# A change to a kernel

A Trainium2 kernel in Tile. Each change is traced through the code before it is run; then its result is given, and at the end why.

## The inputs

From the reference program:

~~~python
D_MODEL = 2048
BATCH = 1
SEQ = 256
DEPTH = 2
GRID_W = 64
CTX_LEN = 256
GLA_HEADS = 4
GLA_DK = 256
GLA_DV = 256
GLA_KEY_W = GLA_HEADS * GLA_DK
GLA_VAL_W = GLA_HEADS * GLA_DV
GLA_GATE_RANK = 16
GLA_TAU = 16.0
GLA_CHUNK = 64
CONV_W = D_MODEL // 2
CONV_K = 3
POOL_W = D_MODEL
POOL_WINDOWS = (2, 4, 8, 16)
POOL_GROUP = POOL_W // len(POOL_WINDOWS)
E_SIZES = (GLA_KEY_W, GLA_VAL_W, GLA_GATE_RANK, GLA_GATE_RANK, GLA_KEY_W, GLA_VAL_W,
           CONV_W, CONV_W, CONV_W, CONV_W)
E_IN = sum(E_SIZES)
E_STATE_COLS = GLA_KEY_W + GLA_VAL_W + 2 * GLA_GATE_RANK
E_MIX = GLA_VAL_W + CONV_W
O_IN = 2 * POOL_W
LN_EPS = 1e-5
kernel_name = 'hybrid_gla_shortconv_pool_deepnorm_prefix'
_drawn_inputs = setup_inputs
def setup_inputs(seed: int = 0) -> dict:
    key = jax.random.key(seed)
    ks = jax.random.split(key, 20)
    ne = (DEPTH + 1) // 2
    no = DEPTH // 2
    beta = (8.0 * DEPTH) ** -0.25
    def nrm(k, shape, s):
        return jax.random.normal(k, shape, jnp.float32) * s
    return {
        'x': nrm(ks[0], (BATCH, SEQ, D_MODEL), 1.0),
        'c': nrm(ks[1], (BATCH, D_MODEL), 1.0),
        'ctx': nrm(ks[2], (BATCH, CTX_LEN, D_MODEL), 1.0),
        'c_ctx': nrm(ks[3], (D_MODEL,), 1.0),
        'w_ada': nrm(ks[4], (DEPTH, D_MODEL, 3 * D_MODEL), 0.5 * D_MODEL ** -0.5),
        'b_ada': nrm(ks[5], (DEPTH, 3 * D_MODEL), 0.02),
        'ln_g': 1.0 + nrm(ks[6], (DEPTH, D_MODEL), 0.02),
        'ln_b': nrm(ks[7], (DEPTH, D_MODEL), 0.02),
        'w_in_e': nrm(ks[8], (ne, D_MODEL, E_IN), D_MODEL ** -0.5),
        'w_gate_f': nrm(ks[9], (ne, GLA_GATE_RANK, GLA_KEY_W), GLA_GATE_RANK ** -0.5),
        'b_gate_f': nrm(ks[10], (ne, GLA_KEY_W), 0.1),
        'w_gate_b': nrm(ks[11], (ne, GLA_GATE_RANK, GLA_KEY_W), GLA_GATE_RANK ** -0.5),
        'b_gate_b': nrm(ks[12], (ne, GLA_KEY_W), 0.1),
        'gla_norm_w': 1.0 + nrm(ks[13], (ne, GLA_DV), 0.02),
        'conv_w': nrm(ks[14], (ne, CONV_K, CONV_W), CONV_K ** -0.5),
        'w_out_e': nrm(ks[15], (ne, E_MIX, D_MODEL), beta * E_MIX ** -0.5),
        'w_in_o': nrm(ks[16], (no, D_MODEL, O_IN), D_MODEL ** -0.5),
        'w_pool': nrm(ks[17], (no, len(POOL_WINDOWS), POOL_GROUP, POOL_GROUP), POOL_GROUP ** -0.5),
        'pool_scale': 1.0 + nrm(ks[18], (no, POOL_W), 0.02),
        'w_out_o': nrm(ks[19], (no, POOL_W, D_MODEL), beta * POOL_W ** -0.5),
    }
def setup_inputs(seed=0):
    import zlib
    import numpy as np
    out = dict(_drawn_inputs(seed))
    spreads = {}
    factors = {'ctx': 6.51,
     'c_ctx': 8.0,
     'b_ada': 6.833,
     'w_gate_f': 8.0,
     'b_gate_f': 8.0,
     'w_gate_b': 8.0,
     'b_gate_b': 8.0,
     'gla_norm_w': 48.163,
     'pool_scale': 49.293}
    for name, (base, spread) in spreads.items():
        noise = np.random.default_rng([zlib.crc32(name.encode()), seed]).standard_normal(out[name].shape)
        drawn = base * np.exp(spread * noise) if base else spread * noise
        out[name] = jnp.asarray(drawn.astype(out[name].dtype))
    for name, factor in factors.items():
        out[name] = (out[name] * factor).astype(out[name].dtype)
    return out
~~~

## The kernel

This version passes the check below. Parts that the changes do not touch are left out, as marked.

~~~python
import math
from contextlib import ExitStack, contextmanager
import concourse.bass as bass
import concourse.tile as tile
from concourse import mybir
from concourse.masks import make_identity
from concourse._compat import with_exitstack
F32 = mybir.dt.float32
F32R = mybir.dt.float32r
I32 = mybir.dt.int32
AF = mybir.ActivationFunctionType
ALU = mybir.AluOpType
AX = mybir.AxisListType
PSUM = bass.MemoryType.PSUM
P = 128
D = 2048
KT = D // P
SEQ = 256
NSLOT = 31
TAU = 16.0
EPS = 1e-5
ALPHA = math.sqrt(2.0)
ADA_V = 3
ADA_SLOT = None
ADA_PE = ((), ())
HALVES = True
UF_ACT = 1
KRAW = False
GW_AT = 12
ADA_0 = {}
ADA_ORDER = "cgh"
ADA_O = 1
ADA_PRIO = 0
ADA_C = 0.8
ADA_X = 0.4
ADA_1 = 0.55
LA_LOAD = 2
FILLS = {2: [(0, 0, 2)], 4: [(0, 2, 2)], 6: [(0, 4, 2)], 8: [(0, 6, 2)]}
FILL_PRIO = 0
SPLIT_PRIO = 300
SPLIT_PRIO0 = 0
XC_PRIO = 0
SPLIT_0 = 2
ADA_ENG = ("v", "v", "v", "v")
WIDE_E = 2
WIDE_1 = (2, 3)
PRE_1 = 2
LN_PRIO = 400
WIDE_O = 2
B_V = 4500
B_X = 3000
LA_SPLIT = 1
JG = 4
STAGES = (1, 1, 2, 2, 2, 2, 2, 2, 2)
@with_exitstack
def kernel_body(
    ctx: ExitStack,
    tc: tile.TileContext,
    x: bass.AP,
    c: bass.AP,
    ctx_in: bass.AP,
    c_ctx: bass.AP,
    w_ada: bass.AP,
    b_ada: bass.AP,
    ln_g: bass.AP,
    ln_b: bass.AP,
    w_in_e: bass.AP,
    w_gate_f: bass.AP,
    b_gate_f: bass.AP,
    w_gate_b: bass.AP,
    b_gate_b: bass.AP,
    gla_norm_w: bass.AP,
    conv_w: bass.AP,
    w_out_e: bass.AP,
    w_in_o: bass.AP,
    w_pool: bass.AP,
    pool_scale: bass.AP,
    w_out_o: bass.AP,
    out: bass.AP,
):
    nc = tc.nc
    names = {}
    def nm(s):
        names[s] = names.get(s, 0) + 1
        return f"{s}_{names[s]}"
    cpool = ctx.enter_context(tc.tile_pool(name="cpool", bufs=1))
    wraw = ctx.enter_context(tc.tile_pool(name="wraw", bufs=4))
    whp = ctx.enter_context(tc.tile_pool(name="whp", bufs=4))
    wlp = ctx.enter_context(tc.tile_pool(name="wlp", bufs=4))
    s4p = ctx.enter_context(tc.tile_pool(name="s4p", bufs=NSLOT))
    accp = ctx.enter_context(tc.tile_pool(name="accp", bufs=4, space=PSUM))
    mpp = ctx.enter_context(tc.tile_pool(name="mpp", bufs=4, space=PSUM))
    @contextmanager
    def prio(offset):
        old = tc.cur_priority
        tc.cur_priority = max(0, old + offset)
        start = tc.cur_priority
        yield
        tc.cur_priority = old + tc.cur_priority - start
    def const(shape, dt, name):
        return cpool.tile(shape, dt, tag=name, name=name)
    def slot(shape, dt=F32, name="s"):
        return s4p.tile(shape, dt, tag="s4", name=nm(name))
    def mp(shape, name="mp"):
        return mpp.tile(shape, F32, tag="mp", name=nm(name))
    def acc_bank(name="acc"):
        return accp.tile([P, 512], F32, tag="acc", name=nm(name))
    def raw_tile(shape, name="raw"):
        return wraw.tile(shape, F32, tag="raw", name=nm(name))
    smp = ctx.enter_context(tc.tile_pool(name="smp", bufs=2))
    def small(shape, name):
        return smp.tile(shape, F32, tag=name, name=nm(name))
    x0, cx0, o0 = x[0], ctx_in[0], out[0]
    ident = const([P, P], F32, "ident")
    make_identity(nc, ident)
    def load_unit(src, k0, nk, n0, nw=512):
        small_ = KRAW and nk * nw <= 1024
        r = slot([P, nk, nw], F32, "kraw") if small_ else raw_tile([P, nk, nw])
        nc.sync.dma_start(
            r, src[k0 * P : (k0 + nk) * P, n0 : n0 + nw].rearrange("(k p) n -> p k n", p=P)
        )
        return r
    def split_unit(r, nk, wide=False):
        parts = []
        for j in range(0, nk, 2):
            w = min(2, nk - j)
            if wide:
                h, l = slot([P, w, 512], F32R, "swh"), slot([P, w, 512], F32R, "swl")
            else:
                h = whp.tile([P, w, 512], F32R, tag="wh", name=nm("wh"))
                l = wlp.tile([P, w, 512], F32R, tag="wl", name=nm("wl"))
            nc.scalar.copy(h, r[:, j : j + w, :])
            nc.vector.tensor_tensor(out=l, in0=r[:, j : j + w, :], in1=h.bitcast(F32), op=ALU.subtract)
            for i in range(w):
                parts.append((h[:, i, :], l[:, i, :]))
        return parts
    specs = []
    wide = set()
    n0_done = [False]
    wst = {"l": 0, "s": 0, "u": 0}
    wraws, wparts = {}, {}
    def w_ahead(nl, ns):
        top = len(specs)
        while wst["s"] < min(top, wst["u"] + ns):
            w_load(wst["s"] + 1)
            i = wst["s"]
            with prio(-SPLIT_PRIO if n0_done[0] else -SPLIT_PRIO0):
                wparts[i] = split_unit(wraws.pop(i), specs[i][2], i in wide)
            wst["s"] = i + 1
        w_load(min(top, wst["u"] + nl))
    def w_load(n):
        while wst["l"] < n:
            i = wst["l"]
            wraws[i] = load_unit(*specs[i])
            wst["l"] = i + 1
    def w_next(spec, nl=None, ns=None):
        i = wst["u"]
        assert specs[i][1:] == spec[1:], (specs[i], spec)
        w_ahead(1 + (LA_LOAD if nl is None else nl), 1 + (LA_SPLIT if ns is None else ns))
        wst["u"] = i + 1
        return wparts.pop(i)
    def mm3(acc, u, w, start, stop):
        (uh, ul), (wh, wl) = u, w
        nc.tensor.matmul(out=acc, lhsT=uh, rhs=wh, start=start, stop=False)
        nc.tensor.matmul(out=acc, lhsT=uh, rhs=wl, start=False, stop=False)
        nc.tensor.matmul(out=acc, lhsT=ul, rhs=wh, start=False, stop=stop)
    rows0 = slot([32, P], F32, "rows0")
    rows1 = slot([96, P], F32, "rows1")
    rows2 = slot([26, P], F32, "rows2")
    crow = slot([32, P], F32, "crow")
    def as_rows(ap1d):
        return ap1d.rearrange("(k p) -> k p", p=P)
    nc.sync.dma_start(crow[0:16, :], as_rows(c[0]))
    nc.scalar.dma_start(crow[16:32, :], as_rows(c_ctx))
    xcs = {}
    def load_xc(k0, n, q=nc.sync):
        w, n0 = n * P, k0 * P
        with prio(-XC_PRIO):
            xc = slot([P, 4, w], F32, "xc")
            q.dma_start(xc[:, 0:2, :], x0[:, n0 : n0 + w].rearrange("(t p) n -> p t n", p=P))
            q.dma_start(xc[:, 2:4, :], cx0[:, n0 : n0 + w].rearrange("(t p) n -> p t n", p=P))
        return xc
    nc.scalar.dma_start(rows0, as_rows(b_ada[0, 0 : 2 * D]))
    xcs[0] = load_xc(0, STAGES[0], nc.scalar)
    nc.gpsimd.dma_start(rows1[0:32, :], as_rows(b_ada[1, 0 : 2 * D]))
    nc.gpsimd.dma_start(rows1[32:48, :], as_rows(ln_g[0]))
    nc.gpsimd.dma_start(rows1[48:64, :], as_rows(ln_b[0]))
    nc.gpsimd.dma_start(rows1[64:72, :], as_rows(b_gate_f[0]))
    nc.gpsimd.dma_start(rows1[72:80, :], as_rows(b_gate_b[0]))
    nc.gpsimd.dma_start(rows1[80:88, :], as_rows(conv_w[0, 0]))
    nc.gpsimd.dma_start(rows1[88:96, :], as_rows(conv_w[0, 1]))
    nc.gpsimd.dma_start(rows2[0:8, :], as_rows(conv_w[0, 2]))
    nc.gpsimd.dma_start(rows2[8:24, :], as_rows(pool_scale[0]))
    nc.gpsimd.dma_start(rows2[24:26, :], as_rows(gla_norm_w[0]))
    sel4 = const([P, 4], F32, "sel4")
    nc.vector.tensor_reduce(out=sel4, in_=ident.rearrange("p (g v) -> p v g", g=4)[:, 0:4, :], axis=AX.X, op=ALU.add)
    sil = const([P, KT, 34], F32, "sil")
    nc.vector.memset(sil, 0.0)
    pc = mp([P, 32], "pc")
    nc.tensor.transpose(out=pc, in_=crow, identity=ident[:32, :32])
    nc.scalar.activation(sil[:, :, 2:4], pc.rearrange("p (v k) -> p k v", v=2), AF.Silu)
    colT = const([P, 154], F32, "colT")
    nbg = const([P, 16], F32, "nbg")
    bT = [colT[:, 0:32], colT[:, 32:64]]
    lngT, lnbT = colT[:, 64:80], colT[:, 80:96]
    bgT = [colT[:, 96:104], colT[:, 104:112]]
    pscT, gwT = colT[:, 136:152], colT[:, 152:154]
    cwT = [colT[:, 112:120], colT[:, 120:128], colT[:, 128:136]]
    def cols_0():
        pc0 = mp([P, 32], "pc0")
        nc.tensor.transpose(out=pc0, in_=rows0, identity=ident[:32, :32])
        nc.vector.tensor_copy(colT[:, 0:32], pc0)
    def cols_1():
        pc1 = mp([P, 122], "pc1")
        nc.tensor.transpose(out=pc1[:, 0:96], in_=rows1, identity=ident[:96, :96])
        nc.tensor.transpose(out=pc1[:, 96:122], in_=rows2, identity=ident[:26, :26])
        nc.vector.tensor_copy(colT[:, 32:154], pc1)
        nc.vector.tensor_scalar(out=nbg, in0=colT[:, 96:112], scalar1=-1.0, scalar2=None, op0=ALU.mult)
    wr_acc = slot([P, 1024], F32, "wr_acc")
    wr = wr_acc[:, 0:512].rearrange("p (k n) -> p k n", n=32)
    r_acc = wr_acc[:, 512:1024]
    nc.gpsimd.dma_start(wr, w_in_e[0][:, D : D + 32].rearrange("(k p) n -> p k n", p=P))
    def mod_rows(k0, n):
        nw = n * P
        ps = mp([P, nw], "ada")
        nk = 2048 // nw
        for half, c0 in ((0, D + k0 * P), (1, k0 * P)):
            for kk in range(0, KT, nk):
                r = load_unit(w_ada[0], kk, nk, c0, nw)
                for j in range(nk):
                    kt = kk + j
                    g = kt % 4
                    nc.tensor.matmul(
                        out=ps[32 * g : 32 * g + 32, :], lhsT=sil[:, kt, 2 - 2 * half : 34 - 2 * half], rhs=r[:, j, :],
                        start=half == 0 and kt < 4, stop=half == 1 and kt >= KT - 4,
                    )
        return ps
    arow_ins = []
    def to_cols(ps, nw):
        n = nw // P
        a = small([P, 512], "arow")
        arow_ins.append(nc.scalar.copy(a[:, :nw], ps))
        pt = mp([P, n, 4], "adaT")
        for q in range(n):
            nc.tensor.matmul(out=pt[:, q, :], lhsT=a[:, q * P : (q + 1) * P], rhs=sel4, start=True, stop=True)
        return pt
    def add_bias(dst, pt, bias, one):
        if one:
            nc.vector.scalar_tensor_tensor(out=dst, in0=pt, scalar=1.0, in1=bias, op0=ALU.add, op1=ALU.add)
        else:
            nc.vector.tensor_tensor(out=dst, in0=pt, in1=bias, op=ALU.add)
    modT = const([P, KT, 4], F32, "modT")
    scT, shT = modT[:, :, 0:2], modT[:, :, 2:4]
    uxh, uxl, uch, ucl = [], [], [], []
    for q in range(4):
        uxh.append(slot([P, 4, SEQ], F32R, "uxh"))
        uxl.append(slot([P, 4, SEQ], F32R, "uxl"))
        uch.append(slot([P, 4, SEQ], F32R, "uch"))
        ucl.append(slot([P, 4, SEQ], F32R, "ucl"))
    def utile(m, kt):
        hs, ls = (uxh, uxl) if m < 2 else (uch, ucl)
        s = slice((m % 2) * P, (m % 2) * P + P)
        return hs[kt // 4][:, kt % 4, s], ls[kt // 4][:, kt % 4, s]
    knat = [slot([P, 1024], F32, "knat") for _ in range(4)]
    W_E, W_P, W_OE, W_OO, W_O = w_in_e[0], w_pool[0], w_out_e[0], w_out_o[0], w_in_o[0]
    k0 = 0
    for n in STAGES:
        for nb in range(2):
            specs.append((W_E, k0, n, nb * 512))
        k0 += n
        for nb, kt, nk in FILLS.get(k0, ()):
            specs.append((W_E, kt, nk, 1024 + nb * 512))
            wide.add(len(specs) - 1)
    def block(src, n0, quads=range(4)):
        for q in quads:
            specs.append((src, 4 * q, 4, n0))
    OE_ORDER = [(0, (0, 2, 3)), (1, (0, 2, 3)), (0, (1,)), (1, (1,)), (2, (0, 1, 2, 3)), (3, (0, 1, 2, 3))]
    OO_ORDER = [(nb, (0, 1, 2, 3)) for nb in range(4)]
    def widen(n):
        wide.update(range(len(specs) - n, len(specs)))
    filled = [[kt + j for f in FILLS.values() for nb, kt, nk in f if nb == n for j in range(nk)] for n in range(2)]
    V_Q = [[q for q in range(4) if 4 * q not in filled[n]] for n in range(2)]
    for nb in range(2):
        block(W_E, 1024 + nb * 512, V_Q[nb])
    for nb in range(2):
        block(W_E, 2080 + nb * 512)
    for nb in range(2):
        block(W_E, 3104 + nb * 512)
    for i in range(2):
        for n0 in (5152, 6176, 7200, 4128):
            block(W_E, n0 + i * 512)
    for nb, qs in OE_ORDER:
        block(W_OE, nb * 512, qs)
    widen(WIDE_E)
    ODD = ("g0", "x0", "x1", "p0", "x2", "p1", "x3", "p2", "g1", "p3", "g2", "g3")
    for s in ODD:
        g = int(s[1])
        if s == "g0":
            wide.update(len(specs) + i for i in WIDE_1)
        if s[0] == "p":
            block(W_P[g], 0, (0,))
# ... lines 302 to 307 left out
    def stage_u(k0, n):
        w, n0 = n * P, k0 * P
        xc = xcs.pop(k0, None)
        if xc is None:
            xc = load_xc(k0, n)
        xs, cs = xc[:, 0:2, :], xc[:, 2:4, :]
        ps = mod_rows(k0, n)
        if k0 == 0:
            cols_0()
        if k0 == 4:
            cols_1()
        if k0 == GW_AT:
            gate_weights()
        pt = to_cols(ps, w)
        ks = slice(k0, k0 + n)
        add_bias(scT[:, ks, :], pt[:, :, 0:2], bT[0][:, 16 + k0 : 16 + k0 + n].unsqueeze(2).to_broadcast([P, n, 2]), True)
        add_bias(shT[:, ks, :], pt[:, :, 2:4], bT[0][:, ks].unsqueeze(2).to_broadcast([P, n, 2]), False)
        for j in range(n):
            kt = k0 + j
            if kt % 2 == 0:
                quad_u.append(slot([P, 2, 512], F32, "u"))
            u = quad_u[-1]
            px = mp([P, 512], "px")
            for t in range(2):
                nc.tensor.transpose(out=px[:, t * P : (t + 1) * P], in_=xs[:, t, j * P : (j + 1) * P], identity=ident)
                nc.tensor.transpose(out=px[:, 256 + t * P : 256 + (t + 1) * P], in_=cs[:, t, j * P : (j + 1) * P], identity=ident)
            ux, uc = u[:, kt % 2, 0:256], u[:, kt % 2, 256:512]
            nc.scalar.activation(ux, px[:, 0:256], AF.Identity, bias=shT[:, kt, 0:1], scale=scT[:, kt, 0:1])
            nc.vector.tensor_scalar(
                out=uc, in0=px[:, 256:512], scalar1=scT[:, kt, 1:2], scalar2=shT[:, kt, 1:2], op0=ALU.mult, op1=ALU.add
            )
            q, i = kt // 4, kt % 4
            nc.scalar.copy(uxh[q][:, i, :], ux)
            nc.scalar.copy(uch[q][:, i, :], uc)
            nc.vector.tensor_tensor(out=uxl[q][:, i, :], in0=ux, in1=uxh[q][:, i, :].bitcast(F32), op=ALU.subtract)
            nc.vector.tensor_tensor(out=ucl[q][:, i, :], in0=uc, in1=uch[q][:, i, :].bitcast(F32), op=ALU.subtract)
            if i == 3:
                pr = mp([P, 512], "pr")
                for g in range(4):
                    kk = kt - 3 + g
                    nc.tensor.matmul(
                        out=pr[32 * g : 32 * g + 32, :], lhsT=wr[:, kk, :], rhs=quad_u[kk // 2][:, kk % 2, :],
                        start=True, stop=True,
                    )
                if q == 0:
                    nc.vector.tensor_copy(r_acc, pr)
                else:
                    nc.vector.tensor_tensor(out=r_acc, in0=pr, in1=r_acc, op=ALU.add)
    def stage_k(k0, n):
        for nb in range(2):
            parts = w_next((W_E, k0, n, nb * 512), 0, 0)
            for m in range(4):
                acc = acc_bank("kacc")
                for j in range(n):
                    mm3(acc, utile(m, k0 + j), parts[j], j == 0, j == n - 1)
                dst = knat[m][:, nb * 512 : (nb + 1) * 512]
                if k0 == 0:
                    nc.scalar.copy(dst, acc)
                else:
                    nc.vector.tensor_tensor(out=dst, in0=acc, in1=dst, op=ALU.add)
    wps = []
    def gate_weights():
        for d, wg in enumerate((w_gate_f, w_gate_b)):
            w0 = slot([96, 1024], F32, "wg")
            nc.vector.memset(w0, 0.0)
            for b in range(3):
                nc.scalar.dma_start(w0[32 * b + 16 * d : 32 * b + 16 * d + 16, :], wg[0])
            wp = slot([96, 1024], F32R, "wp")
            nc.scalar.copy(wp, w0)
            nc.vector.tensor_tensor(out=wp[32:64, :], in0=w0[32:64, :], in1=wp[32:64, :].bitcast(F32), op=ALU.subtract)
            wps.append(wp)
    vnat = []
    def v_fill(nb, kt, nk):
        parts = w_next((W_E, kt, nk, 1024 + nb * 512), 0, 0)
        if not vnat:
            vnat.extend(slot([P, 1024], F32, "vnat") for _ in range(4))
        with prio(FILL_PRIO):
            for m in range(4):
                acc = acc_bank("vfill")
                for j in range(nk):
                    mm3(acc, utile(m, kt + j), parts[j], j == 0, j == nk - 1)
                dst = vnat[m][:, nb * 512 : (nb + 1) * 512]
                if kt == filled[nb][0]:
                    nc.scalar.copy(dst, acc)
                else:
                    nc.vector.tensor_tensor(out=dst, in0=acc, in1=dst, op=ALU.add)
    ones = const([P, P], F32, "ones")
    nc.vector.memset(ones, 1.0)
    scT1 = const([P, KT], F32, "scT1")
    shT1 = const([P, KT], F32, "shT1")
    ada_credit = [0.0, 0.0]
    def ENG(names):
        return names and [{"v": nc.vector, "g": nc.gpsimd}[n] for n in names]
    ada_bg = []
    def pump_ada(n):
        while n > 0 and ada_bg:
            try:
                next(ada_bg[0])
                n -= 1
            except StopIteration:
                ada_bg.pop(0)
    def ada_unit(layer, k0, n0):
        if not ADA_SLOT:
            r = load_unit(w_ada[layer], k0, 4, n0)
            return [r[:, j, :] for j in range(4)]
        q = {"s": nc.sync, "g": nc.gpsimd}[ADA_SLOT]
        parts = []
        for k in (k0, k0 + 2):
            r = slot([P, 2, 512], F32, "araw")
            q.dma_start(r, w_ada[layer][k * P : (k + 2) * P, n0 : n0 + 512].rearrange("(k p) n -> p k n", p=P))
            parts += [r[:, 0, :], r[:, 1, :]]
        return parts
    def ada_acc_gen(layer, n0, hold):
        ps = mp([P, 512], "adl")
        for k0 in range(0, KT, 4):
            r = ada_unit(layer, k0, n0)
            for j in range(4):
                nc.tensor.matmul(
                    out=ps[32 * j : 32 * j + 32, :], lhsT=sil[:, k0 + j, 2:34], rhs=r[j],
                    start=k0 == 0, stop=k0 == KT - 4)
            if k0 < KT - 4:
                yield
        hold.append(ps)
        yield
    gt_done = {}
    def ada_rows_gen(layer, dst, engs):
        for nb in range(4):
            if nb % 2 == 0:
                dst.append(slot([P, 2, 512], F32, "gt"))
            g = dst[nb // 2][:, nb % 2, :]
            n0 = 2 * D + nb * 512
            nc.gpsimd.dma_start(g, b_ada[layer : layer + 1, n0 : n0 + 512].to_broadcast([P, 512]))
            a = small([P, 512], "aacc1")
            for k0 in range(0, KT, 4):
                ada_accum(ada_unit(layer, k0, n0), k0, a, engs)
                if k0 == KT - 4:
                    yield
                    pb = mp([P, 512], "gtb")
                    nc.tensor.matmul(out=pb, lhsT=ones, rhs=a, start=True, stop=True)
                    nc.vector.tensor_tensor(out=g, in0=pb, in1=g, op=ALU.add)
                    gt_done.setdefault(id(dst), set()).add(nb)
                yield
    def ada_accum(r, k0, a, engs):
        e = engs[(k0 // 4) % len(engs)]
        with prio(ADA_PRIO):
            for j in range(4):
                sc = sil[:, k0 + j, 2:3]
                if k0 + j == 0:
                    e.tensor_scalar(out=a, in0=r[j], scalar1=sc, scalar2=None, op0=ALU.mult)
                else:
                    e.scalar_tensor_tensor(out=a, in0=r[j], scalar=sc, in1=a, op0=ALU.mult, op1=ALU.add)
    def ada_cols_gen(layer, n0, dst, bias, one, engs, on_pe=()):
        for nb in range(4):
            ns = slice(4 * nb, 4 * nb + 4)
            if nb in on_pe:
                hold = []
                for _ in ada_acc_gen(layer, n0 + nb * 512, hold):
                    if not hold:
                        yield
                add_bias(dst[:, ns], to_cols(hold[0], 512)[:, :, 0], bias[:, ns], one)
                yield
                continue
            a = small([P, 512], "aacc1")
            for k0 in range(0, KT, 4):
                ada_accum(ada_unit(layer, k0, n0 + nb * 512), k0, a, engs)
                yield
            yield
# ... lines 475 to 479 left out
    jobs = {
        "c": lambda: ada_cols_gen(1, D, scT1, bT[1][:, 16:32], True, ENG(ADA_ENG[0]), ADA_PE[0]),
        "h": lambda: ada_cols_gen(1, 0, shT1, bT[1][:, 0:16], False, ENG(ADA_ENG[1]), ADA_PE[1]),
        "g": lambda: ada_rows_gen(0, gt0, ENG(ADA_ENG[2])),
    }
    ada_bg.extend(jobs[n]() for n in ADA_ORDER)
    prev, k0 = None, 0
# ... lines 487 to 505 left out
    def pump(budget):
        bg_credit[0] = min(bg_credit[0], 0.0) + budget
        while bg_credit[0] > 0 and bg:
            try:
                bg_credit[0] -= next(bg[0])
            except StopIteration:
                bg.pop(0)
    def drain(gen=None):
        while bg and (gen is None or gen in bg):
            pump(1e9 if gen is None else 1)
    later = []
    def flush():
        now, later[:] = later[:], []
        for f in now:
            f()
    def tick(budget):
        flush()
        pump(budget)
        ada_credit[0] += ada_credit[1]
        pump_ada(int(ada_credit[0]))
        ada_credit[0] -= int(ada_credit[0])
    def gemm(src, n0, quads, ms, getu, accs, first=True, last=True, budget=0.0):
        for qi, q in enumerate(quads):
            parts = w_next((src, 4 * q, 4, n0))
            for j0 in range(0, 4, JG):
                for m in ms:
                    for j in range(j0, j0 + JG):
                        mm3(accs[m], getu(m, 4 * q + j), parts[j],
                            first and qi == 0 and j == 0, last and qi == len(quads) - 1 and j == 3)
            tick(budget)
    def gemm_by_tile(groups, getu, done, budget=0.0, between=None, halves=False):
        units = [(src, n0, q) for src, n0, quads, accs, last in groups for q in quads]
        parts = {}
        for i, (src, n0, q) in enumerate(units):
            parts[n0, q] = w_next((src, 4 * q, 4, n0), LA_LOAD, max(0, min(len(units) - 1 - i, LA_SPLIT)))
        for m in range(2):
            for gi, (src, n0, quads, accs, last) in enumerate(groups):
                cols = [slice(0, 256), slice(256, 512)] if halves and m else [slice(0, 512)]
                if halves and m:
                    accs.append(acc_bank("oacc"))
                for ci, cs in enumerate(cols):
                    for q in quads:
                        for j in range(4):
                            wh, wl = parts[n0, q][j]
                            mm3(accs[m + ci][:, cs], getu(m, 4 * q + j), (wh[:, cs], wl[:, cs]), q == quads[0] and j == 0, last and q == quads[-1] and j == 3)
                    if last:
                        done(m, cs, ci == len(cols) - 1)
            if m == 0 and between:
                between()
        for _ in units:
            tick(budget)
    LEVELS = (1, 2, 4, 8, 16, 32)
# ... lines 558 to 581 left out
    def to_channels(nat, dst, use_act):
        n = len(dst) * 4
        for ct in range(0, n, 2):
# ... lines 585 to 591 left out
            if use_act:
                nc.scalar.copy(d, pt)
            else:
                nc.vector.tensor_copy(d, pt)
            yield 700
    def kt_gen():
        yield from to_channels(knat[0:2], kTx, True)
        yield from to_channels(knat[2:4], kTc, True)
    gates = {}
    def gate_gen():
        pr = mp([96, 512], "rsel")
        nc.tensor.matmul(out=pr, lhsT=sel, rhs=r_acc, start=True, stop=True)
        rp = slot([96, 512], F32R, "rp")
        ins = nc.scalar.copy(rp, pr)
        nc.vector.tensor_tensor(out=rp[64:96, :], in0=pr[64:96, :], in1=rp[64:96, :].bitcast(F32), op=ALU.subtract)
        with tc.issue_after(ins.ins):
            load = nc.scalar.preload_act_table_set("natural_log_exp_and_others")
        yield 2000
        for hp in range(2):
            res = {}
            for d in range(2):
                pt = []
                g = slot([P, 4, SEQ], F32, "G")
                e = slot([P, 4, SEQ], F32, "E")
                for half in range(2):
                    a = slot([P, 2, 512], F32, "ga")
                    for i in range(2):
                        ci = half * 2 + i
                        ct = hp * 4 + ci
                        pz = mp([P, 512], "pz")
# ... lines 622 to 628 left out
                    nc.scalar.activation(a, a, AF.Ln, bias=1.0, scale=1.0)
                    h2 = slice(2 * half, 2 * half + 2)
                    nc.vector.tensor_tensor(out=a[:, :, 0:256], in0=a[:, :, 0:256], in1=g[:, h2, :], op=ALU.add)
                    nc.vector.tensor_tensor(out=a[:, :, 256:512], in0=a[:, :, 256:512], in1=e[:, h2, :], op=ALU.add)
                    pt.append(a)
                    yield 2500
                for half in range(2):
                    xin = pt[half][:, :, 0:256]
                    cin = pt[half][:, :, 256:512]
                    go = g[:, 2 * half : 2 * half + 2, :]
                    eo = e[:, 2 * half : 2 * half + 2, :]
                    for i in range(2):
                        gi, xi, ei, ci = go[:, i, :], xin[:, i, :], eo[:, i, :], cin[:, i, :]
# ... lines 642 to 667 left out
    for nb in range(2):
        accs = [acc_bank("vacc") for _ in range(4)]
        gemm(W_E, 1024 + nb * 512, V_Q[nb], range(4), utile, accs, budget=B_V)
        for m in range(4):
# ... lines 672 to 674 left out
            else:
                nc.scalar.copy(dst, accs[m])
    qT = [slot([P, 4, SEQ], F32, "qT") for _ in range(2)]
    def x_block(n0, evac, budget):
        accs = [acc_bank("xacc") for _ in range(2)]
        gemm(W_E, n0, range(4), range(2), utile, accs, budget=budget)
        for m in range(2):
            evac(m, accs[m])
# ... lines 683 to 686 left out
        later.append(lambda nb=nb, qn=qn: [0 for _ in to_channels([qn[:, 0, :], qn[:, 1, :]], [qT[nb]], True)])
# ... lines 688 to 691 left out
    def gla_gen(hp):
# ... lines 693 to 695 left out
        def halves(t, m):
            return t.rearrange("p c (n two m) -> p (c n) two m", two=2, m=m)
        def exps(t):
            nc.scalar.activation(t, t, AF.Exp, scale=-1.0 / TAU)
        def mul(o, a, b):
            nc.vector.tensor_tensor(out=o, in0=a, in1=b, op=ALU.mult)
        def sub(o, a, b):
            nc.vector.tensor_tensor(out=o, in0=a, in1=b, op=ALU.subtract)
        S = slot([P, 4, P], F32, "S")
        def scores(xk, xq, flip=0):
            ps = mp([P, 4, 32], "ps")
            for h in range(2):
                for t in range(2):
                    for ct in range(2):
                        for b in range(4):
                            k0, q0 = t * P + 32 * b, t * P + 32 * (b ^ flip)
                            nc.tensor.matmul(
                                out=ps[32 * b : 32 * b + 32, 2 * h + t, :], lhsT=xk[:, 2 * h + ct, k0 : k0 + 32],
                                rhs=xq[:, 2 * h + ct, q0 : q0 + 32], start=ct == 0, stop=ct == 1)
            return ps
        ps = scores(kt_, qt)
        nc.vector.tensor_tensor(out=S32, in0=ps, in1=two_i.unsqueeze(1).to_broadcast([P, 4, 32]), op=ALU.mult)
        yield 700
        def fill_in(m, xk, xq):
            ps = scores(xk, xq, m // 32)
            if m < 32:
                nc.vector.copy_predicated(out=S32, mask=masks[m].unsqueeze(1).to_broadcast([P, 4, 32]), data=ps)
            else:
                for b in range(4):
                    r = slice(32 * b, 32 * b + 32)
                    f = 32 * (b ^ 1)
                    nc.scalar.copy(S[r, :, f : f + 32], ps[r])
                    nc.scalar.copy(S[r, :, r], S32[r])
        todo = None
        for m in LEVELS:
# ... lines 731 to 761 left out
        def ch(t):
            return t.rearrange("p c (n t) -> p (c n) t", t=64)
# ... lines 764 to 770 left out
        yield 6500
        ps = mp([P, 4, P], "p64")
        for h in range(2):
            for t in range(2):
                lo, hi = slice(t * P, t * P + 64), slice(t * P + 64, t * P + P)
                for ct in range(2):
                    cc = 2 * h + ct
                    nc.tensor.matmul(out=ps[0:64, 2 * h + t, 64:128], lhsT=kf[:, cc, lo], rhs=gf[:, cc, hi], start=ct == 0, stop=ct == 1)
                for ct in range(2):
                    cc = 2 * h + ct
                    nc.tensor.matmul(out=ps[64:128, 2 * h + t, 0:64], lhsT=kb[:, cc, hi], rhs=gb[:, cc, lo], start=ct == 0, stop=ct == 1)
        nc.vector.tensor_copy(S[0:64, :, 64:128], ps[0:64, :, 64:128])
        nc.vector.tensor_copy(S[64:128, :, 0:64], ps[64:128, :, 0:64])
        yield 1000
        def scale(t, s, n, w=1):
            sl = t[:, :, 64 * n : 64 * (n + w)]
            mul(sl, sl, s.to_broadcast([P, 4, 64 * w]))
# ... lines 788 to 790 left out
        scale(kb, bl[:, :, 2:3], 3)
        ps = mp([P, 4, P], "pcr")
        for h in range(2):
            for d in range(2):
                k_, q_ = (kf, gf) if d == 0 else (kb, gb)
                j0, i0 = (0, P) if d == 0 else (P, 0)
                for ct in range(2):
                    cc = 2 * h + ct
                    nc.tensor.matmul(out=ps[:, 2 * h + d, :], lhsT=k_[:, cc, j0 : j0 + P], rhs=q_[:, cc, i0 : i0 + P], start=ct == 0, stop=ct == 1)
        X = slot([P, 4, P], F32, "X")
        nc.scalar.copy(X, ps)
        mul(gl2, gl[:, :, 0:1], gl[:, :, 1:2])
        mul(bl2, bl[:, :, 2:3], bl[:, :, 3:4])
# ... lines 804 to 808 left out
        C = slot([P, 4, SEQ], F32, "C")
        for h in range(2):
            ps = mp([P, 2, SEQ], "pcx")
            for t in range(2):
                n = 0
                for k_, q_ in ((kcf, gf), (kcb, gb)):
                    for ct in range(2):
                        cc = 2 * h + ct
                        nc.tensor.matmul(out=ps[:, t, :], lhsT=k_[:, cc, t * P : (t + 1) * P], rhs=q_[:, cc, :], start=n == 0, stop=n == 3)
                        n += 1
            nc.scalar.copy(C[:, 2 * h : 2 * h + 2, :], ps)
            yield 600
        ybh[hp] = slot([P, 4, SEQ], F32R, "ybh")
# ... lines 822 to 844 left out
        for t in range(2):
# ... lines 846 to 849 left out
            for q in range(2):
                wcol, hq = gwT[:, q : q + 1], ybh[hp][:, q::2, isl]
                nc.scalar.activation(hq, pt[:, q::2, :], AF.Copy, scale=wcol)
                nc.vector.scalar_tensor_tensor(
                    out=ybl[hp][:, q::2, isl], in0=pt[:, q::2, :], scalar=wcol, in1=hq.bitcast(F32), op0=ALU.mult, op1=ALU.subtract)
            yield 2000
    eps = const([P, 1], F32, "eps")
    nc.vector.memset(eps, EPS)
    last_silu = [None]
    def ln_exp_tables():
        with tc.issue_after(last_silu[0].ins):
            return nc.scalar.preload_act_table_set("natural_log_exp_and_others")
    def rsqrt_act(v):
        a, t, y = (small([P, 1], f"ra{n}") for n in "aty")
        nc.scalar.activation(t, v, AF.Ln, bias=eps, scale=1.0)
        nc.scalar.activation(y, t, AF.Exp, scale=-0.5)
        nc.vector.tensor_scalar(out=a, in0=v, scalar1=EPS, scalar2=-0.5, op0=ALU.add, op1=ALU.mult)
        nc.vector.scalar_tensor_tensor(out=t, in0=y, scalar=a, in1=y, op0=ALU.mult, op1=ALU.mult)
        nc.vector.scalar_tensor_tensor(out=y, in0=t, scalar=1.5, in1=y, op0=ALU.add, op1=ALU.mult)
        return y
# ... lines 870 to 885 left out
    def gb_evac(nb):
        gs[nb] = slot([P, 2, 512], F32, "gs")
        def f(m, a):
            nc.scalar.activation(gs[nb][:, m, :], a, AF.Silu)
        return f
    bg.append(gla_gen(0))
    bg.append(gla_gen(1))
    B = B_X
# ... lines 894 to 897 left out
    def conv(i, u, g):
# ... lines 899 to 903 left out
        for c2 in range(0, 4, 2):
# ... lines 905 to 920 left out
            nc.vector.tensor_tensor(out=dd, in0=pp, in1=dd, op=ALU.mult)
            nc.scalar.copy(yh[:, c2 : c2 + 2, :], dd)
            nc.vector.tensor_tensor(out=yl[:, c2 : c2 + 2, :], in0=dd, in1=yh[:, c2 : c2 + 2, :].bitcast(F32), op=ALU.subtract)
    for i in range(2):
        n0 = i * 512
        u = slot([P, 2, 512], F32, "ca")
        g = slot([P, 2, 512], F32, "cg")
        x_block(5152 + n0, lambda m, a: nc.scalar.copy(u[:, m, :], a), B)
        x_block(6176 + n0, lambda m, a: nc.vector.tensor_tensor(out=u[:, m, :], in0=a, in1=u[:, m, :], op=ALU.mult), B)
        def silu_evac(m, a):
            last_silu[0] = nc.scalar.activation(g[:, m, :], a, AF.Silu)
        x_block(7200 + n0, silu_evac, B)
        x_block(4128 + n0, lambda m, a: nc.vector.tensor_tensor(out=g[:, m, :], in0=a, in1=g[:, m, :], op=ALU.mult), B)
        later.append(lambda i=i, u=u, g=g: conv(i, u, g))
    def ln_blocks(src, order, getu, res, gt, budget, after, before=None, between=None, halves=False):
        rt, accs, seen = {}, {}, {}
        def add(nb, m, cs=slice(0, 512)):
            if nb not in rt:
                rt[nb] = res(nb)
            while ada_bg and not (len(gt) > nb // 2 and nb in gt_done.get(id(gt), ())):
                pump_ada(1)
            t = small([P, 512], "arow")[:, cs]
            nc.vector.tensor_tensor(out=t, in0=accs[nb][m + (cs.start > 0)][:, cs], in1=gt[nb // 2][:, nb % 2, cs], op=ALU.mult)
            r = rt[nb][:, m, cs]
            nc.vector.scalar_tensor_tensor(out=r, in0=r, scalar=ALPHA, in1=t, op0=ALU.mult, op1=ALU.add)
            parts = [r] if not (halves and m) or cs != slice(0, 512) else [r[:, 0:256], r[:, 256:512]]
            for v in parts:
                nc.vector.bn_stats(out=cst[m][:, seen_st[m], :], in_=v)
                seen_st[m] += 1
        def done(m, cs, end):
            with prio(-LN_PRIO if m else 0):
                add(order[-1][0], m, cs)
                if not end:
                    return
                mv = small([P, 2], "mv")
                nc.vector.bn_aggr(out=mv, in_=cst[m][:, 0 : seen_st[m], :])
                after(m, rt, mv[:, 0:1], mv[:, 1:2])
        seen_st = [0, 0]
        for nb, qs in order[:-1]:
            if 1 in qs:
                drain()
            if nb not in accs:
                accs[nb] = [acc_bank("oacc") for _ in range(2)]
                seen[nb] = 0
            gemm(src, nb * 512, qs, range(2), getu, accs[nb], first=seen[nb] == 0, last=seen[nb] + len(qs) == 4, budget=budget)
            seen[nb] += len(qs)
            if seen[nb] == 4:
# ... lines 968 to 972 left out
        accs[nb] = [acc_bank("oacc") for _ in range(2)]
        gemm_by_tile([(src, nb * 512, qs, accs[nb], True)], getu, done, between=between, halves=halves)
        return rt
    cst = [const([P, 4 + 4 * m, 6], F32, f"cst{m}") for m in range(2)]
    def getu_e(m, kt):
        h, l = (ybh, ybl) if kt < 8 else (yah, yal)
        i = (kt % 8) // 4
        s = slice(m * P, (m + 1) * P)
        return h[i][:, kt % 4, s], l[i][:, kt % 4, s]
    def res0(nb):
        r = slot([P, 2, 512], F32, "xr")
        nc.gpsimd.dma_start(r, x0[:, nb * 512 : (nb + 1) * 512].rearrange("(t p) n -> p t n", p=P))
        return r
# ... lines 986 to 989 left out
    def cols_ab():
        ln_exp_tables()
        pump_ada(1000)
        nc.vector.tensor_tensor(out=A1, in0=lngT, in1=scT1, op=ALU.mult)
        nc.vector.tensor_tensor(out=B1, in0=lnbT, in1=scT1, op=ALU.mult)
        nc.vector.tensor_tensor(out=B1, in0=B1, in1=shT1, op=ALU.add)
    def to_u1(m, rt, mean, var):
        rstd = rsqrt_act(var)
        ms = slice(m * P, (m + 1) * P)
        for nb in range(4):
# ... lines 1000 to 1003 left out
            r = rt[nb][:, m, :]
            nc.vector.tensor_scalar(out=r, in0=r, scalar1=mean, scalar2=rstd, op0=ALU.subtract, op1=ALU.mult)
            pt = mp([P, 4, P], "xT")
            for j in range(4):
                nc.tensor.transpose(out=pt[:, j, :], in_=r[:, j * P : (j + 1) * P], identity=ident)
            uf = ufs[nb][:, :, ms]
            for j in range(4):
# ... lines 1011 to 1013 left out
                else:
                    nc.vector.tensor_scalar(out=uf[:, j, :], in0=pt[:, j, :], scalar1=A1[:, kt : kt + 1], scalar2=B1[:, kt : kt + 1], op0=ALU.mult, op1=ALU.add)
            nc.scalar.copy(u1h[nb][:, :, ms], uf)
            nc.vector.tensor_tensor(out=u1l[nb][:, :, ms], in0=uf, in1=u1h[nb][:, :, ms].bitcast(F32), op=ALU.subtract)
    rt = ln_blocks(W_OE, OE_ORDER, getu_e, res0, gt0, B, to_u1, cols_ab, lambda: w_ahead(PRE_1 + 1, PRE_1))
    def row_steps():
        for nb in range(4):
            if nb % 2 == 0:
                dms.append([slot([P, 8, P], F32R, f"dm{i}") for i in range(3)])
            dh, dl, dx = (t[:, 4 * (nb % 2) : 4 * (nb % 2) + 4, :] for t in dms[-1])
            d = slot([P, 4, 192], F32, "d")
            uf = ufs[nb]
            nc.vector.tensor_tensor(out=d, in0=uf[:, :, 64:256], in1=uf[:, :, 0:192], op=ALU.subtract)
            for hi, lo, src in ((dh, dl, d[:, :, 0:128]), (dx[:, :, 0:64], dx[:, :, 64:128], d[:, :, 128:192])):
                nc.scalar.copy(hi, src)
                nc.vector.tensor_tensor(out=lo, in0=src, in1=hi.bitcast(F32), op=ALU.subtract)
    row_steps()
    def bcast_row(row, nb):
        t = slot([P, 512], F32, "row")
        nc.gpsimd.dma_start(t, row[nb * 512 : (nb + 1) * 512].unsqueeze(0).to_broadcast([P, 512]))
        return t
    def x1_gen():
        for nb in range(4):
            for row, op in ((ln_g[0], ALU.mult), (ln_b[0], ALU.add)):
                t = bcast_row(row, nb)
                nc.vector.tensor_tensor(out=rt[nb], in0=rt[nb], in1=t.unsqueeze(1).to_broadcast([P, 2, 512]), op=op)
                yield 1200
    ada_bg.append(ada_rows_gen(1, gt1, ENG(ADA_ENG[3])))
    ada_credit[1] = ADA_1
    B = 2500
    def getu_1(m, kt):
        s = slice(m * P, (m + 1) * P)
        return u1h[kt // 4][:, kt % 4, s], u1l[kt // 4][:, kt % 4, s]
    def o_block(n0, evac):
        accs = [acc_bank("xacc") for _ in range(2)]
        gemm(W_O, n0, range(4), range(2), getu_1, accs, budget=B)
        for m in range(2):
            evac(m, accs[m])
# ... lines 1052 to 1054 left out
    def d_block(n0, evac):
        accs = [acc_bank("xacc") for _ in range(2)]
        for q in range(4):
            parts = w_next((W_O, 4 * q, 4, n0))
            for j in range(4):
                kt = 4 * q + j
                dh, dl, dx = (t[:, kt % 8, :] for t in dms[kt // 8])
                wh, wl = parts[j]
                f, l = kt == 0, kt == KT - 1
                nc.tensor.matmul(out=accs[0], lhsT=dh, rhs=wh, start=f, stop=False)
                nc.tensor.matmul(out=accs[0], lhsT=dl, rhs=wh, start=False, stop=False)
                nc.tensor.matmul(out=accs[1], lhsT=dx, rhs=wh, start=f, stop=False)
                nc.tensor.matmul(out=accs[0], lhsT=dh, rhs=wl, start=False, stop=l)
                nc.tensor.matmul(out=accs[1], lhsT=dx, rhs=wl, start=False, stop=l)
            tick(B)
        for m in range(2):
            evac(m, accs[m])
    def pool_in(g, xp):
        X = slot([P, 4, SEQ], F32, "X1")
# ... lines 1074 to 1080 left out
        def R(t, r, n=1):
            return t[:, :, 64 * r : 64 * (r + n)]
# ... lines 1083 to 1088 left out
        else:
            tt(out=e2, in0=e2, in1=R(X, 3), op=ALU.add)
            if g == 1:
                ts(out=R(z, 0), in0=e0, scalar1=0.5, scalar2=None, op0=ALU.mult)
                tt(out=R(z, 1), in0=e1, in1=e0, op=ALU.subtract)
                stt(out=R(z, 2), in0=e1, scalar=-2.0, in1=e2, op0=ALU.mult, op1=ALU.add)
                stt(out=R(z, 3), in0=e2, scalar=-2.0, in1=e1, op0=ALU.mult, op1=ALU.subtract)
                tt(out=R(z, 2), in0=R(z, 2), in1=e0, op=ALU.subtract)
                for r, v in ((1, 1.0 / 3.0), (2, 0.25), (3, 1.0 / 3.0)):
                    ts(out=R(z, r), in0=R(z, r), scalar1=v, scalar2=None, op0=ALU.mult)
# ... lines 1099 to 1104 left out
        zl = slot([P, 4, SEQ], F32R, "zl")
        nc.scalar.copy(zh, z)
        tt(out=zl, in0=z, in1=zh.bitcast(F32), op=ALU.subtract)
        zs[g] = (zh, zl)
    def to_y1(g, gate):
# ... lines 1110 to 1112 left out
        for c2 in range(0, 4, 2):
# ... lines 1114 to 1117 left out
            for j in range(2):
                cc = c2 + j
                wcol, hq = pscT[:, 4 * g + cc : 4 * g + cc + 1], yh[:, cc, :]
                nc.scalar.activation(hq, pt[:, j, :], AF.Copy, scale=wcol)
                stt(out=yl[:, cc, :], in0=pt[:, j, :], scalar=wcol, in1=hq.bitcast(F32), op0=ALU.mult, op1=ALU.subtract)
    gates1, pooled = {}, {}
    def gate_evac(g):
        gates1[g] = slot([P, 2, 512], F32, "gate")
        def f(m, a):
            last_silu[0] = nc.scalar.activation(gates1[g][:, m, :], a, AF.Silu)
        return f
    for s in ODD:
# ... lines 1130 to 1134 left out
        elif s[0] == "x":
            xp = slot([P, 2, 512], F32, "xp")
            d_block(g * 512, lambda m, a: nc.scalar.copy(xp[:, m, :], a))
            later.append(lambda g=g, xp=xp: pool_in(g, xp))
            if g == 0:
                bg.append(x1_gen())
        elif s[0] == "p":
            accs = [acc_bank("pacc") for _ in range(2)]
            def getz(m, kt):
                c = slice(m * P, (m + 1) * P)
                return zs[g][0][:, kt, c], zs[g][1][:, kt, c]
# ... lines 1146 to 1150 left out
            else:
                pooled[g] = slot([P, 2, 512], F32, "pooled")
                for m in range(2):
                    nc.scalar.copy(pooled[g][:, m, :], accs[m])
        else:
            o_block(D + g * 512, gate_evac(g))
# ... lines 1157 to 1159 left out
    def getu_o(m, kt):
        s = slice(m * P, (m + 1) * P)
        return y1h[kt // 4][:, kt % 4, s], y1l[kt // 4][:, kt % 4, s]
# ... lines 1163 to 1171 left out
    def finish(m, rt, mean, var):
        rstd = rsqrt_act(var)
        for nb in range(4):
            r = rt[nb][:, m, :]
            nc.vector.scalar_tensor_tensor(out=r, in0=r, scalar=mean, in1=lgb[nb][:, 0, :], op0=ALU.subtract, op1=ALU.mult)
            nc.vector.scalar_tensor_tensor(out=r, in0=r, scalar=rstd, in1=lgb[nb][:, 1, :], op0=ALU.mult, op1=ALU.add)
            nc.sync.dma_start(o0[m * P : (m + 1) * P, nb * 512 : (nb + 1) * 512], r)
    ln_blocks(W_OO, OO_ORDER, getu_o, lambda nb: rt[nb], gt1, B, finish, ln_exp_tables, halves=HALVES)
_INS = ['x', 'c', 'ctx', 'c_ctx', 'w_ada', 'b_ada', 'ln_g', 'ln_b', 'w_in_e', 'w_gate_f', 'b_gate_f', 'w_gate_b',
        'b_gate_b', 'gla_norm_w', 'conv_w', 'w_out_e', 'w_in_o', 'w_pool', 'pool_scale', 'w_out_o']
_OUTS = [((1, 256, 2048), 'float32')]
def kernel(**inputs):
    import numpy as _np
    import concourse.bacc as _bacc
    import concourse.tile as _tile
    from concourse import mybir as _mybir
    from concourse.bass_utils import run_bass_kernel_spmd as _run
    nc = _bacc.Bacc("TRN2", target_bir_lowering=False, num_devices=1)
    arrays, args = {}, []
    for name in _INS:
        a = _np.ascontiguousarray(inputs[name])
        arrays[f"in_{name}_dram"] = a
        args.append(nc.dram_tensor(f"in_{name}_dram", a.shape, _mybir.dt.from_np(a.dtype), kind="ExternalInput").ap())
    for i, (shape, dtype) in enumerate(_OUTS):
        dt = _mybir.dt.from_np(_np.dtype(dtype))
        args.append(nc.dram_tensor(f"out_{i}_dram", shape, dt, kind="ExternalOutput").ap())
# ... lines 1198 to 1203 left out
~~~

## The check

Each version is built for the chip and then run in the instruction-level simulator with its race detector on. The run must end, and the outputs must be finite and agree with the reference within bounds. A version can fail by a data race, a semaphore race, a deadlock, NaN or inf, wrong values, a read of memory that it has not written, or a refusal by the build. The simulator fills memory that was never written with NaN and refuses most reads of bytes that still belong to an earlier tile. Tile gives a tile its slot at its first write; tiles of one tag take their slots in the order in which the code first writes them, while other ready work may be reordered; a deadlock over slots is found when the kernel is built.

## Change 1, to the kernel above

~~~diff
--- before.py
+++ after.py
@@ -17,6 +17,7 @@
 KT = D // P
 SEQ = 256
 NSLOT = 31
+NRAW = 12
 TAU = 16.0
 EPS = 1e-5
 ALPHA = math.sqrt(2.0)
@@ -84,9 +85,8 @@
         names[s] = names.get(s, 0) + 1
         return f"{s}_{names[s]}"
     cpool = ctx.enter_context(tc.tile_pool(name="cpool", bufs=1))
-    wraw = ctx.enter_context(tc.tile_pool(name="wraw", bufs=4))
+    wraw = ctx.enter_context(tc.tile_pool(name="wraw", bufs=NRAW))
     whp = ctx.enter_context(tc.tile_pool(name="whp", bufs=4))
-    wlp = ctx.enter_context(tc.tile_pool(name="wlp", bufs=4))
     s4p = ctx.enter_context(tc.tile_pool(name="s4p", bufs=NSLOT))
     accp = ctx.enter_context(tc.tile_pool(name="accp", bufs=4, space=PSUM))
     mpp = ctx.enter_context(tc.tile_pool(name="mpp", bufs=4, space=PSUM))
@@ -114,23 +114,24 @@
     ident = const([P, P], F32, "ident")
     make_identity(nc, ident)
     def load_unit(src, k0, nk, n0, nw=512):
-        small_ = KRAW and nk * nw <= 1024
-        r = slot([P, nk, nw], F32, "kraw") if small_ else raw_tile([P, nk, nw])
-        nc.sync.dma_start(
-            r, src[k0 * P : (k0 + nk) * P, n0 : n0 + nw].rearrange("(k p) n -> p k n", p=P)
-        )
-        return r
-    def split_unit(r, nk, wide=False):
+        w = 1024 // nw
+        pieces = []
+        for k in range(k0, k0 + nk, w):
+            n = min(w, k0 + nk - k)
+            r = raw_tile([P, n, nw])
+            nc.sync.dma_start(r, src[k * P : (k + n) * P, n0 : n0 + nw].rearrange("(k p) n -> p k n", p=P))
+            pieces.append((r, n))
+        return pieces
+    def split_unit(pieces, nk, wide=False):
         parts = []
-        for j in range(0, nk, 2):
-            w = min(2, nk - j)
+        for r, w in pieces:
             if wide:
                 h, l = slot([P, w, 512], F32R, "swh"), slot([P, w, 512], F32R, "swl")
             else:
                 h = whp.tile([P, w, 512], F32R, tag="wh", name=nm("wh"))
-                l = wlp.tile([P, w, 512], F32R, tag="wl", name=nm("wl"))
-            nc.scalar.copy(h, r[:, j : j + w, :])
-            nc.vector.tensor_tensor(out=l, in0=r[:, j : j + w, :], in1=h.bitcast(F32), op=ALU.subtract)
+                l = wraw.tile([P, w, 512], F32R, tag="raw", name=nm("wl"))
+            nc.scalar.copy(h, r)
+            nc.vector.tensor_tensor(out=l, in0=r, in1=h.bitcast(F32), op=ALU.subtract)
             for i in range(w):
                 parts.append((h[:, i, :], l[:, i, :]))
         return parts
@@ -226,12 +227,12 @@
         nk = 2048 // nw
         for half, c0 in ((0, D + k0 * P), (1, k0 * P)):
             for kk in range(0, KT, nk):
-                r = load_unit(w_ada[0], kk, nk, c0, nw)
+                r = [p[:, i, :] for p, w in load_unit(w_ada[0], kk, nk, c0, nw) for i in range(w)]
                 for j in range(nk):
                     kt = kk + j
                     g = kt % 4
                     nc.tensor.matmul(
-                        out=ps[32 * g : 32 * g + 32, :], lhsT=sil[:, kt, 2 - 2 * half : 34 - 2 * half], rhs=r[:, j, :],
+                        out=ps[32 * g : 32 * g + 32, :], lhsT=sil[:, kt, 2 - 2 * half : 34 - 2 * half], rhs=r[j],
                         start=half == 0 and kt < 4, stop=half == 1 and kt >= KT - 4,
                     )
         return ps
@@ -408,8 +409,7 @@
                 ada_bg.pop(0)
     def ada_unit(layer, k0, n0):
         if not ADA_SLOT:
-            r = load_unit(w_ada[layer], k0, 4, n0)
-            return [r[:, j, :] for j in range(4)]
+            return [p[:, i, :] for p, w in load_unit(w_ada[layer], k0, 4, n0) for i in range(w)]
         q = {"s": nc.sync, "g": nc.gpsimd}[ADA_SLOT]
         parts = []
         for k in (k0, k0 + 2):
~~~

### Trace

1. The diff, hunk by hunk.
 - Constant `NRAW = 12` is added.
 - Pool `wraw` goes from 4 to 12 buffers; pool `wlp` goes away. `whp` keeps 4.
 - `load_unit` now makes one `[P, n, nw]` tile per piece, `w = 1024 // nw`, each with its own DMA, and returns `(tile, n)` pairs. `KRAW` is no longer read there.
 - `split_unit` walks those pieces. The low half `l` moves from tag `wl` to tag `raw` of `wraw`.
 - `mod_rows` and `ada_unit` flatten the pieces into a list of `[P, nw]` slices.
 - No PSUM bank or explicit semaphore is touched.

2. Space. Before, a raw tile was up to 4×512×4 = 8192 B, times 4 = 32768 B; `wl` was 2×512×4 = 4096 B, times 4 = 16384 B; together 49152 B per partition. After, every `raw` tile is at most 1024×4 = 4096 B, times 12 = 49152 B. The sum is identical, so no space refusal arises from this.

3. Do the pieces cover the same weights?
 - `nw=512`, `nk=4`: `w=2`, pieces at k0 and k0+2, n=2 each. `nk=2`: one piece. `nk=1` (first stages): `n = min(2, 1) = 1`, one `[P,1,512]` piece.
 - `mod_rows` with n=1: `nw=128`, `nk=16`, `w=8`, pieces at 0 and 8, giving 16 slices. With n=2: `nw=256`, `nk=8`, `w=4`, pieces at kk and kk+4, giving 8 slices.
 - Slice j is thus k-tile kk+j, matching `kt = kk + j` and `lhsT=sil[:, kt, ...]`. The DMA slice `src[k * P : (k + n) * P, ...]` fills the whole piece, so nothing unwritten is read. Indices agree.

4. Does `split_unit` give the same parts? The old loop used `w = min(2, nk - j)`; the new pieces for 512 columns have precisely those widths. `h` and `l` are `[P, w, 512]`, `r` is `[P, w, 512]`. `parts` is appended in k order, so `parts[j]` in `gemm`, `stage_k` and `v_fill` is the same k-tile as before. Names: the comprehension variables `p, w, i` are local, and the local `n` in `load_unit` does not collide with `n0`.

5. Is an F32R low tile legal in a slot that held F32 raw data? The tile is written as F32R by `nc.vector.tensor_tensor(out=l, ...)`, and the matmul reads that same handle. `slot(...)` likewise mixes F32 and F32R under tag `s4`. The operands are in SBUF from partition 0, the two tensor inputs start in one quadrant, and VectorE may write SBUF. Slot reuse from a DMA-written tile to a VectorE-written one is ordered by Tile's releases, which depend on all accessors. Closed.

6. Can the shared ring deadlock? Tiles of tag `raw` take slots in code order, so a raw load may now stand behind a low tile, and a low tile behind a raw load. A cycle needs a tile waiting for a slot while the holders need something ordered behind it. Count the live tiles in a normal `gemm` at unit i, with `w_ahead(3, 2)`:
 - low of i: 2 (split one trip earlier); raw of i+1: 2.
 - splitting i+1 adds 2 low tiles: peak 6.
 - raws of i+1 end at the split; raws of i+2 enter: 2+2+2 = 6.
 - the tick's `ada_unit` adds 2 pieces, read at once by `ada_accum`: 8 of 12.
 First trip: w_next(0) may load and split units 0 and 1, then load 2; the peak is no larger. The last trips of the whole weight list have fewer loads, because of `min(top, ...)`.

7. The early stages: `w_next(..., 0, 0)` gives `w_ahead(1, 1)`, with one or two k-tiles per unit, so one raw and one low at a time, plus 2 pieces per `mod_rows` unit consumed by the matmuls that follow. The driving loop there is left out (with whatever `SPLIT_0` lookahead it has); two-k-tile `stage_k` units add one low tile each, and the unchanged 4 `wh` buffers accompany each such low.

8. `gemm_by_tile` holds all four units until m=1. Would 8 lows plus raws fill the ring? `widen(WIDE_E)` puts the last two units' halves into `s4`, so only 4 lows are in the ring. Run: i=0 splits 0 and 1 and loads 2; i=1 splits 2 (wide) and loads 3; i=2 splits 3 and loads the next unit; i=3 loads one more. At the end there are 4 lows + 4 raws = 8. For the odd layer the widening line is left out; even eight lows there would fit in twelve, with the weight list ending after it.

9. The riskiest place is `between`: `lambda: w_ahead(PRE_1 + 1, PRE_1)`, called after m=0 while m=1 has still to read the four lows. It splits units 0 and 1 of `g0`, which are not wide (`WIDE_1 = (2, 3)`). Their four `h` tiles need `wh` buffers held by the current block until the m=1 matmuls, which come later in code. Their lows need `h`, and the raws of unit 2 now queue behind those lows. Do the m=1 matmuls need any tile behind that point?
 - They read `parts`, already written, `getu_e` tiles and the accumulator.
 - Ring count: 4 old lows + 4 raws + 4 new lows = 12; every new low already has a slot available. The two raws of unit 2 wait for a piece to be released, with nothing on m=1 waiting for them.
 - `add` calls `pump_ada` only while `ada_bg` is non-empty; `cols_ab` contains `pump_ada(1000)`, which empties it. The line that calls `before` is left out, but m=0's `add` precedes `between` anyway.
 The m=1 matmuls can therefore be scheduled, `wh` frees, the splits follow and the raws go free. No cycle.

10. The background loads with `ada_rows_gen(1, ...)`: `r` is loaded and accumulated within the same generator step, with no yield between. Thus no ada piece stays live across a later low, and the count of step 6 holds.

11. Engine side: the extra DMAs are on `nc.sync`, each with its own tile, so Tile's semaphores order each piece separately. The Trainium skill's page on DMA says completion is not FIFO per issuing engine; no line depends on such an order, since every reader names the piece it needs.

12. Weighing: bytes, shapes and coverage match, and ring occupancy stays within 12 wherever it can be counted. The riskiest new access is the low tile's write into the shared ring during `between`; it is closed by the four old lows, four raws and four new lows fitting `NRAW = 12`, and by m=1 needing nothing queued behind them. The left-out stage loop leaves a small doubt over deadlock. The forecast is a pass.

Verdict before the run: it passes the check (chance of passing: 88 in 100).

### Result

The version passed the check. It also gave the right result on a Trainium2 chip.

## Why change 1 passed

A near version was refused by the build:

~~~text
ValueError: only gpsimd can initiate dmas that cast (dtypes that differ, or float32r to float32r), but attempted to cast in_=AP(tensor=DRamTensorHandle(name='in_w_ada_dram', shape=VecI64([2, 2048, 6144]), dtype=dt.float32r, base_partition=0, manual_sbuf_range=None, manual_base_name=None, donated_from=None), offset=2048, ap=[[6144, 128], [786432, 8], [1, 128]], const_val=None, runtime_checks=(), dep_tracking_offset=None) to out=AP(tensor=Tile(name='raw_1_138', shape=VecI64([128, 8, 128]), dtype=dt.float32r, base_partition=0, manual_sbuf_range=None, manual_base_name=None, donated_from=None), offset=0, ap=[[1024, 128], [128, 8], [1, 128]], const_val=None, runtime_checks=(), dep_tracking_offset= [cut]
~~~

From that version to this one:

~~~diff
--- before.py
+++ after.py
@@ -119,8 +119,7 @@
         for k in range(k0, k0 + nk, w):
             n = min(w, k0 + nk - k)
-            r = wraw.tile([P, n, nw], F32R, tag="raw", name=nm("raw"))
-            w_src = src[k * P : (k + n) * P, n0 : n0 + nw].rearrange("(k p) n -> p k n", p=P)
-            nc.sync.dma_start(r, w_src.bitcast(F32R))
-            pieces.append((r.bitcast(F32), n))
+            r = raw_tile([P, n, nw])
+            nc.sync.dma_start(r, src[k * P : (k + n) * P, n0 : n0 + nw].rearrange("(k p) n -> p k n", p=P))
+            pieces.append((r, n))
         return pieces
     def split_unit(pieces, nk, wide=False):
@@ -131,5 +130,5 @@
             else:
                 h = whp.tile([P, w, 512], F32R, tag="wh", name=nm("wh"))
-                l = r.bitcast(F32R)
+                l = wraw.tile([P, w, 512], F32R, tag="raw", name=nm("wl"))
             nc.scalar.copy(h, r)
             nc.vector.tensor_tensor(out=l, in0=r, in1=h.bitcast(F32), op=ALU.subtract)
~~~

The easiest place to break was the type of the weight tile. The low halves must be `F32R` for the matmul, and they now share tag `raw` with the loaded weights. In this version `r = raw_tile([P, n, nw])` is `F32`, and `nc.sync.dma_start` fills it from an `F32` source, so nothing is cast. The weights' `F32R` values arise only in `nc.scalar.copy(h, r)` and in the VectorE subtract into its own tile `l`.

The near version declared the loaded tile `F32R`, loaded it from `w_src.bitcast(F32R)`, and made `l = r.bitcast(F32R)`. Its message names `raw_1_138`, `[128, 8, 128]`, offset 2048: the first `mod_rows` load, where `c0` is `D`. The deciding rule is in the message, "only gpsimd can initiate dmas that cast (... or float32r to float32r)". The Trainium skill's page on DMA agrees: a float32r destination always casts, and casts need GpSimd.

Separate `l` tiles cost slots. Across `between` the count is four old lows, four raws and four new lows, exactly `NRAW = 12`. The remaining `m=1` matmuls need no slot queued behind those. Space stays 49152 bytes.

The trace in hindsight. The forecast was right. Steps 6 and 9 decided it: ring occupancy recounts to 8 in a normal trip and 12 across `between`, and step 2's byte totals hold. One detail of step 8 is false: trip i=0 splits only unit 1, because the last trip of the block before, with `w_ahead(3, 2)`, has already split unit 0; the end count of 4 lows and 4 raws is unchanged. Its fallback of eight lows for the odd layer counts only the ring and leaves out that their eight `h` tiles would not fit the four `whp` buffers. Step 5 asked about `F32R` in a shared slot but not whether the sync DMA's source and destination types need a cast, which is what refused the near version. Step 7 rested on the left-out stage loop, step 8 on the unseen widening for the odd layer, and step 9 partly on the unseen call of `before`. The pass settles the deadlock doubt for this build, and the chip run separately gave the right result.

To carry over. When a change makes loaded weights and `F32R` low halves share a pool tag, check the dtypes at both ends of each sync DMA for a cast, and count the ring's live tiles where lows outlive new splits.
